# A change to a kernel

A Trainium2 kernel in Tile. Each change is traced through the code before it is run; then its result is given, and at the end why.

## The inputs

From the reference program:

~~~python
D_MODEL = 1024
BATCH = 1
SEQ = 256
DEPTH = 1
CHUNK = 64
N_MEM = 256
N_BRANCH = 4
MIX_W = D_MODEL // 2
CONV_WIDTH = 31
GLA_H = 4
GLA_DK = MIX_W // (2 * GLA_H)
GLA_DV = MIX_W // GLA_H
GLA_LOWRANK = 16
GLA_TAU = 16.0
SB_DH = 64
SB_H = MIX_W // SB_DH
SB_BLOCK = 128
LRU_BLOCKS = 8
LRU_BW = MIX_W // LRU_BLOCKS
LRU_CONV = 4
LRU_C = 8.0
MEM_H = 4
MEM_DH = D_MODEL // MEM_H
N_EXPERTS = 32
TOP_K = 4
MOE_FF = D_MODEL
SWIGLU_LIMIT = 7.0
SWIGLU_ALPHA = 1.702
MOE_BLOCK = 128
LN_EPS = 1e-5
DEEPNORM_ALPHA = (2 * DEPTH) ** 0.25
DEEPNORM_BETA = (8 * DEPTH) ** -0.25
IN_SIZES = (MIX_W, MIX_W,
            GLA_H * GLA_DK, GLA_H * GLA_DK, GLA_H * GLA_DV, GLA_H * GLA_DV, GLA_LOWRANK,
            SB_H * SB_DH, SB_H * SB_DH, SB_H * SB_DH,
            MIX_W, MIX_W,
            N_BRANCH * D_MODEL)
IN_COLS = sum(IN_SIZES)
SPLIT_POINTS = tuple(int(v) for v in np.cumsum(IN_SIZES)[:-1])
kernel_name = "hybrid_streaming_encoder_deepnorm_moe"
~~~

The reference program's inputs, by name, type and shape:

~~~text
x: float32 [1, 256, 1024]
mem: float32 [1, 256, 1024]
ln0_g: float32 [1024]
ln0_b: float32 [1024]
w_in: float32 [1, 1024, 9232]
b_in: float32 [1, 9232]
conv_a_w: float32 [1, 31, 512]
conv_a_b: float32 [1, 512]
ln_a_g: float32 [1, 512]
ln_a_b: float32 [1, 512]
gla_wa2: float32 [1, 16, 256]
gla_ba: float32 [1, 256]
gla_norm_g: float32 [1, 128]
conv_d_w: float32 [1, 4, 512]
conv_d_b: float32 [1, 512]
lru_wa: float32 [1, 8, 64, 64]
lru_ba: float32 [1, 512]
lru_wx: float32 [1, 8, 64, 64]
lru_bx: float32 [1, 512]
lru_lambda: float32 [1, 512]
w_branch: float32 [1, 4, 512, 1024]
w_out: float32 [1, 1024, 1024]
b_out: float32 [1, 1024]
ln1_g: float32 [1, 1024]
ln1_b: float32 [1, 1024]
ca_wq: float32 [1, 1024, 1024]
ca_wk: float32 [1, 1024, 1024]
ca_wv: float32 [1, 1024, 1024]
ca_wo: float32 [1, 1024, 1024]
ln2_g: float32 [1, 1024]
ln2_b: float32 [1, 1024]
router_w: float32 [1, 1024, 32]
router_b: float32 [1, 32]
moe_w1: float32 [1, 32, 1024, 2048]
moe_b1: float32 [1, 32, 2048]
moe_w2: float32 [1, 32, 1024, 1024]
moe_b2: float32 [1, 32, 1024]
ln3_g: float32 [1, 1024]
ln3_b: float32 [1, 1024]
~~~

## The kernel

This version passes the check below. Parts that the changes do not touch are left out, as marked.

~~~python
from contextlib import ExitStack
import concourse.bass as bass
import concourse.tile as tile
from concourse import mybir
from concourse._compat import with_exitstack
F32 = mybir.dt.float32
F32R = mybir.dt.float32r
BF16 = mybir.dt.bfloat16
I32 = mybir.dt.int32
AF = mybir.ActivationFunctionType
ALU = mybir.AluOpType
AX = mybir.AxisListType
ET = mybir.EngineType
PSUM = bass.MemoryType.PSUM
P = 128
D = 1024
T = 256
NT = 2
KD = 8
NE = 32
# ... lines 21 to 27 left out
ALPHA = 2.0 ** 0.25
# ... lines 29 to 41 left out
def hybrid_layer_kernel(ctx: ExitStack, tc: tile.TileContext, t, dbg=None):
    nc = tc.nc
    V, A, G, PE, S = nc.vector, nc.scalar, nc.gpsimd, nc.tensor, nc.sync
    ctx.enter_context(tc.manual_schedule())
    def dump(name, ap):
        if dbg and name in dbg:
            S.dma_start(dbg[name], ap)
    xrow = t["x"].rearrange("b (n p) d -> p (b n) d", p=P)
    cp = ctx.enter_context(tc.tile_pool(name="consts", bufs=1))
    slots = {}
    def open_ring(names, **kw):
        pool = ctx.enter_context(tc.tile_pool(name="ring_" + names[0], bufs=1, reuse_waits="tile", **kw))
        slots.update((n, pool) for n in names)
    def slot(where, shape, name, dt=F32):
        return slots[where].tile(shape, dt, tag=where, name=name)
    def hi_lo(where, name, n=2 * D):
        w = slot(where, [P, 2, n], name, F32R)
        return w[:, 0, :], w[:, 1, :]
    def by_k(pair):
        return tuple(a.rearrange("p (k t) -> p k t", k=KD) for a in pair)
    open_ring(["m", "raw0", "raw1", "W0", "W1", "W2"])
    pre = ctx.enter_context(ExitStack())
    pmm = pre.enter_context(tc.tile_pool(name="pmm", bufs=2, space=PSUM, reuse_waits="tile"))
    pax = pre.enter_context(tc.tile_pool(name="pax", bufs=2, space=PSUM, reuse_waits="tile"))
    pzs = ExitStack()
    pz = pzs.enter_context(tc.tile_pool(name="pz", bufs=4, space=PSUM, side="right", reuse_waits="tile"))
    br = pre.enter_context(ExitStack())
    bp = br.enter_context(tc.tile_pool(name="branch", bufs=1))
    xs = ctx.enter_context(ExitStack())
    xp = xs.enter_context(tc.tile_pool(name="xp", bufs=1, side="right"))
    xt = [xp.tile([P, D], F32, tag="xt", bufs=2, name=f"xt{i}") for i in range(NT)]
    for i in range(NT):
        S.dma_start(xt[i], xrow[:, i, :])
# ... lines 75 to 86 left out
    def aggr(pool, st, tag):
        mv = pool.tile([P, 2], F32, tag=tag + "mv", name=tag + "mv", bufs=2)
        V.bn_aggr(mv, st)
        rstd = pool.tile([P, 1], F32, tag=tag + "rs", name=tag + "rs", bufs=2)
        A.activation(rstd, mv[:, 1:2], AF.Sqrt, bias=eps)
        return mv[:, 0:1], rstd
# ... lines 93 to 95 left out
    def split(src, hi, lo):
        A.copy(hi, src)
        V.tensor_tensor(lo, src, hi.bitcast(F32), ALU.subtract)
    def mm3(out, wa, xa, ks, first=True, last=True):
        (wh, wl), (xh, xl) = wa, xa
        for i in ks:
            PE.matmul(out, wh(i), xh(i), start=first and i == ks[0], stop=False)
        for i in ks:
            PE.matmul(out, wh(i), xl(i), start=False, stop=False)
        for i in ks:
            PE.matmul(out, wl(i), xh(i), start=False, stop=last and i == ks[-1])
    class Unit:
        def __init__(self, src, k, c, run):
            self.src, self.k, self.c, self.run = src, k, c, run
            self.i = len(queue)
# ... lines 111 to 117 stand in the diff
            if self.i == 0:
                A.copy(hi[:, :D], self.raw[:, :D])
                V.tensor_copy(hi[:, D:], self.raw[:, D:])
                n = 2 * D
            else:
                A.copy(hi, self.raw)
            if n:
                G.tensor_tensor(lo[:, :n], self.raw[:, :n], hi.bitcast(F32)[:, :n], ALU.subtract)
# ... lines 126 to 131 stand in the diff
        for c in sorted(chains, key=lambda c: c is conv[0]):
            if c is conv[0] and heavy:
                heavy.pop()
                continue
            try:
                next(c)
            except StopIteration:
# ... lines 139 to 142 left out
    st_ = {"load": 0, "split": 0, "done": 0}
    def prime(nl, ns):
        while st_["load"] < min(nl, len(queue)):
            queue[st_["load"]].load()
            st_["load"] += 1
        while st_["split"] < min(ns, len(queue)):
            queue[st_["split"]].split()
            st_["split"] += 1
    def step(n=1):
        for _ in range(n):
            i = st_["done"]
# ... lines 154 to 156 left out
            r = queue[i].run(queue[i].w)
            next(r)
            advance()
            for _ in r:
                pass
            st_["done"] += 1
    def cm(ps, j, w, x, k, off=0):
# ... lines 164 to 173 stand in the diff
        pmi[0] += 1
        return pool.tile([P, 2, T], F32, tag=tag, name="ps_mm")
    def to_cm(xn, n, dst, g, b, alloc=None):
        for q in range(2):
            ps = alloc() if alloc else pax.tile([P, 4, P], F32, tag="ax", name="ps_tr")
            for j in range(4):
                k = 4 * q + j
                PE.transpose(ps[:, j, :], xn[:, k * P:(k + 1) * P], ident)
            for j in range(4):
                k = 4 * q + j
                o = dst[:, k, n * P:(n + 1) * P]
                if q:
                    V.tensor_scalar(o, ps[:, j, :], col(g, k), col(b, k), ALU.mult, ALU.add)
                else:
                    A.activation(o, ps[:, j, :], AF.Identity, bias=col(b, k), scale=col(g, k))
    wi = t["w_in"]
# ... lines 190 to 200 stand in the diff
        queue.append(Unit(wi[q], KD, 256, run))
    yh, yl = {}, {}
    gates = {}
    first_merge = []
    held = {}
    def eva_v(q):
        def f(ps):
            held["v", q] = ps
        return f
    def eva_g(q):
        def f(ps):
            sg = ttile(ap, 512, "a_sg").rearrange("p (b t) -> p b t", b=2)
            for j in range(2):
                c = 2 * q + j
                A.activation(sg[:, j, :], ps[:, j, :], AF.Sigmoid, bias=bias_col(512 + c * P))
                V.scalar_tensor_tensor(u[:, c, 30:286], held["v", q][:, j, :], bias_col(c * P), sg[:, j, :], ALU.add, ALU.mult)
        return f
    def ttile(pool, n, tag, bufs=None, dt=F32):
        return pool.tile([P, n], dt, tag=tag, name=tag, bufs=bufs)
# ... lines 220 to 225 left out
    for q in range(2):
        unit_in(q, eva_v(q))
        unit_in(2 + q, eva_g(q))
    prime(1, 0)
    S.dma_start(cols, t["cols"])
# ... lines 231 to 234 left out
    for n in range(NT):
        for j in range(2):
            V.bn_stats(sts[n][:, j, :], xt[n][:, j * 512:(j + 1) * 512])
        mr0.append(aggr(cp, sts[n], "l0"))
# ... lines 239 to 246 left out
    for q in range(2):
        sl = slice(4 * q, 4 * q + 4)
        V.tensor_tensor(hT[:, sl, :], hTf[:, sl, :], hTh[:, sl, :].bitcast(F32), ALU.subtract)
    A.activation(warm, eps, AF.Sigmoid)
    xs.close()
    bb = bp.tile([P, 2, 512], F32, name="bb")
# ... lines 253 to 281 left out
    def small_loads():
        S.dma_start(wlr, t["w_lr"])
        S.dma_start(wa2, t["gla_wa2"])
        S.dma_start(bb[:, 0, :], t["b_in"][0:1, 1536:2048].to_broadcast([P, 512]))
        S.dma_start(bb[:, 1, :], t["b_in"][0:1, 3600:4112].to_broadcast([P, 512]))
        for m in range(2):
            for par in range(2):
                S.dma_start(lru[par * 64:(par + 1) * 64, m], t[("lru_wa", "lru_wx")[m]].rearrange("(j q) c d -> q c j d", q=2)[par])
    ap = br.enter_context(tc.tile_pool(name="br_a", bufs=1))
# ... lines 291 to 293 left out
    def ysplit(n, src):
        yh[n] = ap.tile([P, 4, T], F32R, tag="yhi", bufs=2, name=f"yh{n}")
        yl[n] = ap.tile([P, 4, T], F32R, tag="ylo", bufs=2, name=f"yl{n}")
        split(src, yh[n], yl[n])
# ... lines 298 to 310 left out
    def chain_a():
# ... lines 312 to 315 left out
        V.tensor_tensor(ca, ca, ps_m[:, None, :].to_broadcast([P, 4, T]), ALU.subtract)
# ... lines 317 to 326 left out
        V.tensor_tensor(ca, ca, rs[:, None, :].to_broadcast([P, 4, T]), ALU.mult)
# ... lines 328 to 338 left out
    tcp = xc_.enter_context(tc.tile_pool(name="br_c", bufs=1, reuse_waits="tile"))
    qc, kc = b4(ttile(tcp, 4 * T, "qc")), b4(ttile(tcp, 4 * T, "kc"))
    vc = ttile(tcp, 1024, "vc").rearrange("p (n c) -> p n c", n=NT)
    def ec_q(q):
        def f(ps):
            for j in range(2):
                V.tensor_scalar(qc[:, 2 * q + j, :], ps[:, j, :], bias_col(2576 + q * 256 + j * P), 0.125, ALU.add, ALU.mult)
        return f
    def ec_k(q):
        def f(ps):
# ... lines 349 to 359 stand in the diff
        yl[2] = ap.tile([P, 4, T], F32R, tag="ylo", bufs=2, name="yl2")
        prev = None
        for hp in range(5):
            args, sps = [], []
            if hp < 4:
                for par in range(2):
                    rows = slice(par * 64, par * 64 + 64)
# ... lines 367 to 369 left out
                    args.append(arg)
                for arg in args:
# ... lines 372 to 374 left out
                    sps.append(ab)
            yield
            ws = []
            if prev is not None:
                for arg in prev:
                    w = ttile(tcp, 384, "c_w", 2)
                    A.activation(w, arg, AF.Exp)
                    ws.append(w)
# ... lines 383 to 395 left out
            if prev is not None:
                ps = pax.tile([P, T], F32, tag="ax", name="ps_yc")
                for par in range(2):
                    h = 2 * (hp - 1) + par
                    o = ps[par * 64:par * 64 + 64, :]
                    PE.matmul(o, vc[:, 0, h * 64:(h + 1) * 64], ws[par][:, 0:256], start=True, stop=False, skip_group_check=True)
                    PE.matmul(o[:, P:T], vc[:, 1, h * 64:(h + 1) * 64], ws[par][:, 256:384], start=False, stop=True, skip_group_check=True)
                split(ps, yh[2][:, hp - 1, :], yl[2][:, hp - 1, :])
# ... lines 404 to 406 left out
    tb = xs.enter_context(tc.tile_pool(name="br_b", bufs=1, side="right", reuse_waits="tile"))
    b16, e1, e2, e3 = (ttile(tb, 512, n) for n in ("b16", "e1", "e2", "e3"))
    qd, ki, ke = (b2_(ttile(tb, 512, n)) for n in ("qd", "ki", "ke"))
    vb = ttile(tb, 1024, "vb").rearrange("p (n c) -> p n c", n=NT)
    sil = b4(ttile(tb, 4 * T, "sil"))
    def chain_b0():
        split(wlr, wlr_hi, wlr_lo)
# ... lines 414 to 418 left out
        mm3(ps_l, (lambda i: lrh[:, i, :], lambda i: lrl[:, i, :]), (lambda i: hTh[:, i, :], lambda i: hT[:, i, :]), range(KD))
# ... lines 420 to 426 left out
        for j in range(2):
            sl = slice(j * T, (j + 1) * T)
            V.tensor_scalar(e1[:, sl], ps_x[:, j, :], col("gba", j), 0.0, ALU.add, ALU.min)
            A.activation(e2[:, sl], ps_x[:, j, :], AF.Abs, bias=col("gba", j))
        A.activation(e2, e2, AF.Exp, scale=-1.0)
        A.activation(e2, e2, AF.Ln, bias=1.0)
# ... lines 433 to 437 left out
        V.tensor_tensor(e3.rearrange("p (c s) -> p c s", s=64), b3[:, :, 63:64].to_broadcast([P, 8, 64]), b3, ALU.subtract)
        A.activation(e1, b16, AF.Exp, scale=1.0 / 16.0)
        A.activation(e2, b16, AF.Exp, scale=-1.0 / 16.0)
        A.activation(e3, e3, AF.Exp, scale=1.0 / 16.0)
    def eb_q(ps):
        for j in range(2):
            V.scalar_tensor_tensor(qd[:, j, :], ps[:, j, :], bias_col(1024 + j * P), e1[:, j * T:(j + 1) * T], ALU.add, ALU.mult)
        chains.append(chain_b())
    def eb_k(ps):
# ... lines 447 to 457 stand in the diff
                c = 2 * q + j
                A.activation(sil[:, c, :], ps[:, j, :], AF.Sigmoid, bias=bias_col(2048 + c * P))
            for j in range(2):
                c = 2 * q + j
                V.scalar_tensor_tensor(sil[:, c, :], ps[:, j, :], bias_col(2048 + c * P), sil[:, c, :], ALU.add, ALU.mult)
        return f
    sil_ready = []
    def chain_b():
        yield
        yield
        st = ttile(tb, 8 * P, "st").rearrange("p (n h t) -> p n h t", n=NT, h=4)
        G.memset(st, 0.0)
        for par in range(2):
            ps = pax.tile([P, 4, P], F32, tag="ax", name="ps_st")
            rows = slice(par * 64, (par + 1) * 64)
            for n in range(NT):
                for j in range(2):
                    tk = slice(n * P, (n + 1) * P)
                    PE.matmul(ps[:, 2 * n + j, :], ki[rows, j, tk], qd[rows, j, tk], start=True, stop=True)
            for n in range(NT):
                for j in range(2):
                    V.copy_predicated(st[:, n, 2 * j + par, :], cmask, ps[:, 2 * n + j, :])
# ... lines 480 to 482 left out
        ps = pax.tile([P, 4, P], F32, tag="ax", name="ps_ke")
# ... lines 484 to 491 left out
        for c in range(3):
            ps = pax.tile([P, 2, P], F32, tag="ax", name="ps_kv")
            n, rows = c // 2, slice((c % 2) * 64, (c % 2) * 64 + 64)
            for h in range(4):
                PE.matmul(ps[(h % 2) * 64:(h % 2) * 64 + 64, h // 2, :], ket[rows, n, h // 2, (h % 2) * 64:(h % 2) * 64 + 64],
                          vb[rows, n, h * P:(h + 1) * P], start=True, stop=True, skip_group_check=True)
# ... lines 498 to 505 left out
        for n in range(NT):
            for par in range(2):
                hr = slice(par * 64, par * 64 + 64)
                ps = pax.tile([P, 2, P], F32, tag="ax", name="ps_o")
                for j in range(2):
                    h = 2 * j + par
                    PE.matmul(ps[:, j, :], st[:, n, h, :], vb[:, n, h * P:(h + 1) * P], start=True, stop=False,
# ... lines 513 to 533 left out
        G.tensor_tensor(obf, obf, ms[:, :, None].to_broadcast([P, 8, P]), ALU.mult)
# ... lines 535 to 539 left out
        yb = b4(ttile(tb, 4 * T, "st"))
        for n in range(NT):
            ps = psum().rearrange("p a (b c) -> p (a b) c", c=P)
# ... lines 543 to 549 left out
    td = xs.enter_context(tc.tile_pool(name="br_d", bufs=1, side="right", reuse_waits="tile"))
# ... lines 551 to 555 left out
        def f(ps):
            for j in range(2):
                A.activation(xd[:, 2 * q + j, 3:259], ps[:, j, :], AF.Identity, bias=bias_col(4112 + q * 256 + j * P))
        return f
    def ed_g(q):
        def f(ps):
            for j in range(2):
                A.activation(gl[:, 2 * q + j, :], ps[:, j, :], AF.Gelu_apprx_tanh, bias=bias_col(4624 + q * 256 + j * P))
            if q == 1:
                gl_ready.append(1)
        return f
    gl_ready = []
    def chain_d():
# ... lines 569 to 578 left out
        A.activation(l_e, l_e, AF.Exp, scale=-1.0)
# ... lines 580 to 595 left out
        t2 = xd2.enter_context(tc.tile_pool(name="br_d2", bufs=1, reuse_waits="tile"))
        dr, di, th = (b4(ttile(t2, 4 * T, n)) for n in ("d_r", "d_i", "d_th"))
        ri = (dr, di)
        for m in range(2):
            for q in range(2):
                ps = psum()
                for j in range(2):
                    c = 2 * q + j
                    for par in range(2):
                        rows = slice(par * 64, (par + 1) * 64)
# ... lines 606 to 621 left out
        heavy.append(1)
        V.scalar_tensor_tensor(th, di, 1.0, th, ALU.add, ALU.mult)
        A.activation(th, th, AF.Sqrt, scale=-1.0)
# ... lines 625 to 627 left out
        heavy.append(1)
# ... lines 629 to 636 left out
        heavy.append(1)
# ... lines 638 to 641 left out
        heavy.append(1)
        ysplit(3, th)
    def unit_gate(n, q):
        def run(w):
            ps = psum()
            cm(ps, 0, w, hx, KD)
            yield
            cm(ps, 1, w, hx, KD)
            g = ap.tile([P, 2, T], F32, tag="gate", name="gate", bufs=4)
            gates[n, q] = g
            for j in range(2):
                A.activation(g[:, j, :], ps[:, j, :], AF.Sigmoid, bias=bias_col(5136 + n * D + q * 256 + j * P))
        queue.append(Unit(wi[20 + 4 * n + q], KD, 256, run))
    def unit_wb(n, hf, first):
        def run(w):
            for qq in range(2):
                ps = psum()
                for j in range(2):
                    cm(ps, j, w, (yh[n], yl[n]), 4, off=256 * qq)
                if qq == 0:
                    yield
                q = 2 * hf + qq
                g = gates[n, q]
                m = merged[:, 2 * q:2 * q + 2, :]
                if first:
                    V.tensor_tensor(m, ps, g, ALU.mult)
                else:
                    V.tensor_tensor(g, ps, g, ALU.mult)
                    G.tensor_tensor(m, m, g, ALU.add)
        queue.append(Unit(t["w_branch"][2 * n + hf], 4, 512, run))
    chains_c_done = []
# ... lines 673 to 681 stand in the diff
        unit_in(16 + q, ed_x(q))
    for q in range(2):
        unit_in(8 + q, eb_r(q))
    for q in range(2):
        unit_in(18 + q, ed_g(q))
    for i, n in enumerate((2, 1, 3, 0)):
        if n == 0:
# ... lines 689 to 697 left out
    NMIX = len(queue)
    def until(n):
        step(n - st_["done"])
# ... lines 701 to 703 left out
    chains.append(chain_b0())
# ... lines 705 to 707 left out
    chains.append(conv[0])
    until(7)
    chains.append(chain_c())
    until(16)
    chains.append(chain_d())
    until(18)
    sil_ready.append(1)
# ... lines 715 to 719 left out
    pm4 = pm4s.enter_context(tc.tile_pool(name="pm4", bufs=4, space=PSUM, side="right", reuse_waits="tile"))
# ... lines 721 to 728 left out
    small = ExitStack()
    p3 = small.enter_context(tc.tile_pool(name="p3", bufs=1, side="right", reuse_waits="tile"))
    def bcast(name):
        o = p3.tile([P, D], F32, tag="bcast", name="bc_" + name, bufs=4)
        S.dma_start(o, t[name].rearrange("(o d) -> o d", o=1).to_broadcast([P, D]))
        return o
# ... lines 735 to 741 stand in the diff
        g0, b0, bo = bcast("ln0_g"), bcast("ln0_b"), bcast("b_out")
        for q in range(4):
            yield
            yield
            sl = slice(2 * q, 2 * q + 2)
            split(mf[:, sl, :], mTh[:, sl, :], mTl[:, sl, :])
# ... lines 748 to 753 left out
        for n in range(NT):
            yield
            V.scalar_tensor_tensor(h[:, n, :], h[:, n, :], ALPHA, bo, ALU.mult, ALU.add)
    def unit_k(q):
        def run(w):
            ps = psum()
            cm(ps, 0, w, mx, KD)
            yield
# ... lines 762 to 778 stand in the diff
            cm(ps, 0, w, h1x, KD)
            yield
            cm(ps, 1, w, h1x, KD)
# ... lines 782 to 796 stand in the diff
            (lambda i: w[0][:, i, :], lambda i: w[1][:, i, :]), ks, first, last)
    def eva_o(q, n, ps):
        sl = slice(q * 256, (q + 1) * 256)
        V.scalar_tensor_tensor(h[:, n, sl], h[:, n, sl], ALPHA, ps, ALU.mult, ALU.add)
        V.bn_stats(st2[n][:, q, :], h[:, n, sl])
    def unit_o(q):
        def run(w):
            ps = [psum()[:, 0, :] for _ in range(NT)]
            if q == 0:
                half(ps[0], 0, w, range(6), True, False)
                yield
                half(ps[1], 1, w, range(6), True, False)
                for n in range(NT):
                    half(ps[n], n, w, range(6, 8), False, True)
                    eva_o(q, n, ps[n])
            elif q == 1:
                for n in range(NT):
                    half(ps[n], n, w, range(8), True, True)
                    eva_o(q, n, ps[n])
                    if n == 0:
                        yield
            elif q == 2:
                w2 = (w, queue[st_["done"] + 1].w)
                pss = (ps, [psum()[:, 0, :] for _ in range(NT)])
                half(pss[0][0], 0, w2[0], range(8), True, True)
                eva_o(2, 0, pss[0][0])
                h_in(0, 0, 4)
                half(pss[1][0], 0, w2[1], range(8), True, True)
                eva_o(3, 0, pss[1][0])
                ln2_stats(0)
                yield
                h_in(1, 0, 4)
                half(pss[0][1], 1, w2[0], range(8), True, True)
                eva_o(2, 1, pss[0][1])
                h_in(0, 4, 8)
                half(pss[1][1], 1, w2[1], range(4), True, False)
                logits(0, 0, 8)
                logits(1, 0, 4)
                h_in(1, 4, 6)
                half(pss[1][1], 1, w2[1], range(4, 8), False, True)
                ln2_norm(0)
                choice[0] = choose(0)
                eva_o(3, 1, pss[1][1])
                h_in(1, 6, 8)
                ln2_stats(1)
                place(0)
                logits(1, 4, 6)
                logits(1, 6, 8)
# ... lines 845 to 859 stand in the diff
    chains.append(chain_mem())
    until(NMIX)
    assert not chains, chains
    dump("merged", merged)
# ... lines 864 to 870 stand in the diff
    kT = slot("k", [P, KD, T], "kT")
    vm = slot("v", [P, NT, D], "vm")
    big = ["E", "X", "W1", "W2", "W0", "A"]
    small_ = ["f", "k", "m", "raw0", "raw1", "v", "n", "b"]
    taken = [0, 0]
    def next_slot(is_small):
# ... lines 877 to 881 left out
    for kind in GROUPS:
        groups.append([(free_ranks[c].pop(0), c) for c in KINDS[kind]])
# ... lines 884 to 894 left out
    w1, w2, index, gb3 = [[] for _ in range(NE)], [[] for _ in range(NE)], {}, []
# ... lines 896 to 904 left out
    def load_experts(n):
        while loaded[0] < min(n, len(stream)):
# ... lines 907 to 909 left out
            rows = slice(k * 256, (k + 1) * 256)
            if which == 0:
                w = slot(where, [P, 2, 2 * D], "w1")
                S.dma_start(w, expert_rows("moe_w1", r, rows).rearrange("(p j) c -> p j c", j=2))
                w1[r].append(w)
            elif which == 2:
                w = slot(where, [P, 2, 2 * D], "gb3")
                for j in range(2):
                    S.dma_start(w[:, j, :D], t["ln3_" + "gb"[j]].rearrange("(o d) -> o d", o=1).to_broadcast([P, D]))
                gb3.append(w)
            else:
                w = slot(where, [P, 2, D], "w2")
                S.dma_start(w, expert_rows("moe_w2", r, rows).rearrange("(p j) c -> p j c", j=2))
                w2[r].append(w)
    def pairs(ws):
        return lambda k: ws[k // 2][:, k % 2, :]
    def feature_tile(f0, k):
        f = f0 + k // 2 * 256 + k % 2
        return slice(f, f + 255, 2)
    rwf, rwg = (p3.tile([P, KD, NE], F32, name=n) for n in ("rw", "rwg"))
    rb = p3.tile([P, NE], F32, name="rb")
    rsum = p3.tile([NE, 2], F32, name="rsum")
    rgb = p3.tile([P, 2, NE], F32, name="rgb")
    gb2 = slot("b", [P, 2, D], "gb2")
    gb2p = rt.tile([P, 2, KD // 2, 2], F32, name="gb2p")
    b1f = slot("E", [96, 2 * D], "b1f")
    tri = p3.tile([P, P], BF16, name="tri")
    onesb = p3.tile([P, P], BF16, name="onesb")
    ones32 = p3.tile([P, NE], F32, name="ones32")
    iota = rt.tile([P, T + FB], F32, name="iota")
    aident = rt.tile([P, P], F32, name="aident")
    b12 = rt.tile([P, 2 * D], BF16, name="b12")
# ... lines 942 to 944 left out
    tie = p3.tile([P, NE + 1], F32, name="tie")
    ecol = p3.tile([P, 2], BF16, name="ecol")
    caps = p3.tile([1, NE], F32, name="caps")
    def chain_const():
        S.dma_start(rwf, t["router_w"])
        S.dma_start(rb, t["router_b"].rearrange("(o d) -> o d", o=1).to_broadcast([P, NE]))
        for j in range(2):
            S.dma_start(gb2[:, j, :], t["ln2_" + "gb"[j]].rearrange("(o d) -> o d", o=1).to_broadcast([P, D]))
            S.dma_start(gb2p[:, j], t["ln2_" + "gb"[j]].rearrange("(k p j) -> p k j", p=P, j=2))
        o = _COLS["ln2g"]
        G.tensor_tensor(rwg, rwf, cols[:, o:o + KD, None].to_broadcast([P, KD, NE]), ALU.mult)
# ... lines 956 to 961 left out
        G.affine_select(out=aident, in_=aident, compare_op=ALU.not_equal, fill=ALPHA, base=0, pattern=[[-1, P]],
# ... lines 963 to 966 left out
        for j in range(4):
            rows = slice(32 * j, 32 * j + 32)
# ... lines 969 to 981 left out
        for j in range(3):
            S.dma_start(b1f[32 * j:32 * j + 32, :], t["moe_b1"])
        yield
        yield
        ps = pax.tile([NE, 2], F32, tag="ax", name="ps_rs")
# ... lines 987 to 989 left out
        for rows in (96, 64, 32):
            for q in range(2):
                yield
                sl = slice(q * D, (q + 1) * D)
                A.copy(b1s[:rows, sl], b1f[:rows, sl])
                if rows > 32:
                    V.tensor_tensor(b1f[:rows - 32, sl], b1f[:rows - 32, sl], b1s[:rows - 32, sl], ALU.subtract)
        S.dma_start(b2, t["moe_b2"])
        ps = pax.tile([P, 2, NE], F32, tag="ax", name="ps_rgb")
        for j in range(2):
            PE.matmul(ps[:, j, :], rsum[:, j:j + 1].to_broadcast([NE, P]), ident[:NE, :NE], start=True, stop=True)
        V.tensor_scalar(rgb[:, 0, :], ps[:, 0, :], -1.0, None, ALU.mult)
        V.tensor_tensor(rgb[:, 1, :], ps[:, 1, :], rb, ALU.add)
    chains.append(chain_const())
    step(5)
    h1x = by_k(hi_lo("A", "h1T_hl"))
    hf = slot("f", [P, KD, T], "h1T_f")
    g1, b1 = bcast("ln1_g"), bcast("ln1_b")
    def chain_ln1():
        mr = [aggr(p3, st1[n], "l1") for n in range(NT)]
# ... lines 1010 to 1015 left out
        for q in range(2):
            sl = slice(4 * q, 4 * q + 4)
            split(hf[:, sl, :], h1x[0][:, sl, :], h1x[1][:, sl, :])
# ... lines 1019 to 1022 left out
    chains.append(chain_ln1())
    step(3)
    qT = slot("m", [P, KD, T], "qT")
    v_done = []
    oT = []
    def chain_att(hd):
        yield
        pr = p3.tile([P, NT, T], F32, tag="pr", name="pr", bufs=4)
        ps = pax.tile([P, NT, T], F32, tag="ax", name="ps_sc")
# ... lines 1032 to 1034 left out
        mx_ = p3.tile([P, NT], F32, tag="mx", name="mx", bufs=2)
        sm = p3.tile([P, NT], F32, tag="sm", name="sm", bufs=2)
        V.tensor_reduce(mx_, ps, AX.X, ALU.max, negate=True)
# ... lines 1038 to 1040 left out
        V.tensor_tensor(pr, pr, sm[:, :, None].to_broadcast([P, NT, T]), ALU.mult)
        while hd not in v_done:
            yield
        pt = p3.tile([P, 2, T], F32, tag="pt", name="pt", bufs=2)
        ps = pax.tile([P, 2, T], F32, tag="ax", name="ps_pt")
# ... lines 1046 to 1050 left out
        if not oT:
            oT.extend(by_k(hi_lo("A", "oT_hl")))
        ps = pax.tile([P, 2, T], F32, tag="ax", name="ps_ov")
        for j in range(2):
            for m in range(2):
                PE.matmul(ps[:, j, :], vm[:, m, (2 * hd + j) * P:(2 * hd + j + 1) * P], pt[:, m, :], start=m == 0, stop=m == 1)
        sl = slice(2 * hd, 2 * hd + 2)
        split(ps, oT[0][:, sl, :], oT[1][:, sl, :])
    step(4)
# ... lines 1060 to 1066 stand in the diff
    def ln2_stats(n):
        mv = p3.tile([P, 2], F32, tag="l2mv", name="l2mv", bufs=2)
        V.bn_aggr(mv, st2[n])
        rstd = p3.tile([P, 1], F32, tag="l2rs", name="l2rs", bufs=2)
        A.activation(rstd, mv[:, 1:2], AF.Sqrt, bias=eps)
        mr2[n] = (mv[:, 0:1], rstd)
    def ln2_norm(n):
        mean, rstd = mr2[n]
        nmr = p3.tile([P, 1], F32, tag="l2nm", name="l2nm", bufs=2)
        V.reciprocal(rstd, rstd)
        V.tensor_scalar(nmr, mean, rstd, -1.0, ALU.mult, ALU.mult)
        A.activation(h[:, n, :], h[:, n, :], AF.Identity, bias=nmr, scale=rstd)
    def h_in(n, k0, k1):
        ps = psum().rearrange("p a (b c) -> p (a b) c", c=P)
        for k in range(k0, k1):
            PE.transpose(ps[:, k - k0, :], h[:, n, k * P:(k + 1) * P], ident)
        A.copy(h2T[0][:, k0:k1, n * P:(n + 1) * P], ps[:, :k1 - k0, :])
# ... lines 1084 to 1090 left out
    mskb4 = p3.tile([P, NT, 4 * NE], BF16, name="mskb")
# ... lines 1092 to 1096 left out
    def r(nm, w=NE):
        return p3.tile([P, w], F32, tag="r_" + nm, name="r_" + nm, bufs=2)
# ... lines 1099 to 1115 left out
        A.activation(ex, lg, AF.Exp, bias=ng)
        return ex
    def place(n):
        ps = pax.tile([P, NE], F32, tag="ax", name="ps_pos")
# ... lines 1120 to 1135 left out
    pacc = ctx.enter_context(tc.tile_pool(name="pacc", bufs=1, space=PSUM, side="right", reuse_waits="tile"))
# ... lines 1137 to 1140 left out
    def onehot(sg, key, group):
        for n in range(NT):
            c0 = 0
            for cap in sorted({c for _, c in group}, reverse=True):
                rs = [r for r, c in group if c == cap]
                w = len(rs) * cap
                V.tensor_tensor(sg[:, n, c0:c0 + w].rearrange("p (e s) -> p e s", s=cap),
                                iota[:, None, :cap].to_broadcast([P, len(rs), cap]),
                                key[:, n, rs[0]:rs[-1] + 1, None].to_broadcast([P, len(rs), cap]), ALU.is_equal)
                c0 += w
            yield
        yield
    def gather_mm(pss, sg, w, ns=range(NT)):
        for k, n in [(k, n) for k in range(KD) for n in ns]:
            PE.matmul(pss[k // 4][:, k % 4 * w:(k % 4 + 1) * w], h[:, n, feature_tile(0, k)], sg[:, n, :w],
                      start=n == 0 and k % 4 == 0, stop=n == NT - 1, skip_group_check=True)
    def gather_out(pss, xg, w):
        for i in range(2):
            (V.tensor_copy if i else A.copy)(xg[:, 4 * i:4 * i + 4, :w], pss[i][:, :4 * w].rearrange("p (k s) -> p k s", k=4))
    sg0 = rt.tile([P, NT, P], F32, tag="sg2", name="sg2")
    def onehot0(n):
        V.tensor_tensor(sg0[:, n, :].rearrange("p (e s) -> p e s", s=FB), iota[:, None, :FB].to_broadcast([P, 2, FB]),
                          key[:, n, AHEAD[0]:AHEAD[1] + 1:AHEAD[1] - AHEAD[0], None].to_broadcast([P, 2, FB]), ALU.is_equal)
# ... lines 1164 to 1168 left out
    for n in range(NT):
        if n:
            place(n)
        G.tensor_copy(mskb4[:, n, NE:].rearrange("p (j e) -> p j e", j=3), mskb[:, n, None, :].to_broadcast([P, 3, NE]))
    onehot0(1)
    ex0, ex1 = [exps(n, *choice[n]) for n in range(NT)]
    krow = p3.tile([P, NE + 1], F32, name="krow")
    rank = p3.tile([P, 1], F32, name="rank")
    ps = pax.tile([P, NE + 1], F32, tag="ax", name="ps_cnt")
# ... lines 1178 to 1186 left out
    ps = pax.tile([P, 2 * NE], F32, tag="ax", name="ps_ord")
# ... lines 1188 to 1192 left out
    over = p3.tile([1, NE], F32, name="over")
    novr = p3.tile([1, 1], F32, name="novr")
# ... lines 1195 to 1207 left out
    mp = ctx.enter_context(tc.tile_pool(name="moe", bufs=1, side="right", reuse_waits="tile"))
    xg = mp.tile([P, KD, P], F32, name="xg")
    ph = ctx.enter_context(tc.tile_pool(name="ph", bufs=1, space=PSUM, reuse_waits="tile"))
    py = ctx.enter_context(tc.tile_pool(name="py", bufs=2, space=PSUM, reuse_waits="tile"))
    def one_bank(shape, name):
        return py.tile(shape, F32, tag="y", name=name)
    def two_banks(name):
        ps = ph.tile([P, 2, 512], F32, tag="h", name=name)
        return [ps[:, i, :] for i in range(2)]
    for k in range(KD):
        o, ps = xg[:, k, :], acc[1][k // 4][:, k % 4 * P:(k % 4 + 1) * P]
# ... lines 1219 to 1226 left out
        ps = one_bank([P, 2 * T], "ps_kgT")[96:]
# ... lines 1228 to 1232 left out
        ps = one_bank([P, 2, NT, NE], "ps_kg")
# ... lines 1234 to 1244 left out
    def up(r, cap, x, weight, hp_=None):
        if hp_ is None:
            hp_ = [one_bank([P, 512], "ps_h") for _ in range(2)] if cap == 128 else []
            hp_ += two_banks("ps_h")
        mi = [(m, i) for m in range(2) for i in range(2)]
        for m, i in mi:
            c = (2 * m + i) * 512
            PE.matmul(up_out(cap, hp_, m, i), sel[:96, r:r + 1].to_broadcast([96, cap]), b1s[:, c:c + 512],
# ... lines 1253 to 1260 left out
    def swiglu(cap, hp_, act):
        for i in range(2 if cap == 128 else 1):
            rows = slice(0, 128 if cap > 32 else 64)
# ... lines 1264 to 1287 left out
    def scatter(r, cap, off, tag):
        m = P // cap
        sg = mp.tile([P, NT, P], F32, tag="sc", name="sc")
        for n in range(NT):
            V.tensor_scalar(sg[:, n].rearrange("p (a s) -> p a s", a=m), iota[:, None, off:off + cap].to_broadcast([P, m, cap]),
                            key[:, n, r:r + 1], gate[:, n, r:r + 1], ALU.is_equal, ALU.mult)
        ps = one_bank([P, NT, P], "ps_sc")
# ... lines 1295 to 1299 left out
    def down(cap, at, weight, tag="y"):
        ps = [one_bank([P, 512], "ps_y") for _ in range(2 if cap == 128 else 1)]
        for k in range(KD):
            w = weight(k)
            for q in range(2):
                if cap == 128:
                    o = ps[q]
                elif cap == 64:
# ... lines 1308 to 1312 left out
        y = mp.tile([P, D if tag == "y" else 512], F32, tag=tag, name=tag)
# ... lines 1314 to 1319 left out
    def combine(cap, y, sc, last=False):
        for n in range(NT):
            for q in range(2):
                if cap == 128:
                    a, b = sc[:, n, :], y[:, q * 512:(q + 1) * 512]
                else:
                    rows = slice(q * 64, q * 64 + 64)
                    a, b = sc[rows, n, :], y[rows, :512]
                PE.matmul(acc[n][q], a, b, start=False, stop=last, skip_group_check=True)
    act0 = mp.tile([P, D], F32, name="act0")
    def more_tokens():
        some = [ET.PE, ET.Activation, ET.DVE, ET.SP]
        n_over = nc.values_load(order[0:1, 2 * NE:], engines=some, min_val=0, max_val=NE)
        with tc.If(n_over > 0, preferred_fallthrough_block=False):
            for r in range(NE):
                n_r = nc.values_load(order[0:1, NE + r:NE + r + 1], engines=some, min_val=0, max_val=T)
                with tc.If(n_r > CAPS[r], preferred_fallthrough_block=False):
                    e = nc.values_load(order[0:1, r:r + 1], engines=[ET.Activation], min_val=0, max_val=NE - 1) if r else None
                    def weights(name, c):
                        loads = {}
                        def weight(k):
                            if k // 2 not in loads:
                                w = loads[k // 2] = slot(spare, [P, 2, 2 * D], "w")
                                rows = expert_rows(name, r, slice(k // 2 * 256, k // 2 * 256 + 256), e)
# ... lines 1344 to 1346 left out
                    for off in range(CAPS[r], T, FB):
                        sg = mp.tile([P, NT, P], F32, tag="sc", name="sg1")
                        for n in range(NT):
                            V.tensor_tensor(sg[:, n, :FB], iota[:, off:off + FB], key[:, n, r:r + 1].to_broadcast([P, FB]),
                                            ALU.is_equal)
                        pss = two_banks("ps_g")
                        gather_mm(pss, sg, FB)
                        xo = at_tile(FB, "ao")
                        gather_out(pss, xo, FB)
                        ho = up(r, FB, xo, weights("moe_w1", 2 * D), [one_bank([P, 512], "ps_ho") for _ in range(2)])
# ... lines 1357 to 1360 left out
                        combine(FB, down(FB, at, weights("moe_w2", D), "yo"), so)
    eps3 = mp.tile([P, 1], F32, name="eps3")
    firsts, place_in = {}, {}
    for gi, g in enumerate(groups):
        c0 = 0
        for r, c in g:
            place_in[r] = slice(c0, c0 + c)
            c0 += c
        firsts[g[-1][0]] = gi + 1
    bias2_left = [1, 0]
    for i in range(NE):
        r, cap = units[i]
        pr, pcap = units[i - 1] if i else (None, 0)
        last = i == NE - 1
# ... lines 1375 to 1379 left out
        if last:
# ... lines 1381 to 1383 left out
        if i and (cap == 128 or last):
            sc = scatter(pr, pcap, 0, "ta")
        if last:
            y = down(pcap, at, pairs(w2[pr]))
        hp_ = up(r, cap, xg[:, :, place_in[r]], pairs(w1[r]))
        if i and cap != 128 and not last:
# ... lines 1390 to 1392 left out
        if last:
            sc_last = scatter(r, cap, 0, "sg2")
        swiglu(cap, hp_, act0)
        if last:
            combine(pcap, y, sc)
        if last:
            A.activation(eps3, eps, AF.Sqrt)
        if i and not last:
            y = down(pcap, at, pairs(w2[pr]))
# ... lines 1402 to 1405 left out
        if nxt:
            pss = two_banks("ps_g")
            w = sum(c for _, c in nxt)
            gather_mm(pss, sg2, w)
            gather_out(pss, xg, w)
        at = transpose_act(cap, act0, at_tile(cap, "at"))
        if i and not last:
# ... lines 1413 to 1415 left out
    combine(cap, down(cap, at, pairs(w2[r])), sc_last, True)
    g3, b3_ = gb3[0][:, 0, :D], gb3[0][:, 1, :D]
    orow = t["out"].rearrange("b (n p) d -> p (b n) d", p=P)
    r = slot(result, [P, NT, D], "r")
    st = [mp.tile([P, 2, 6], F32, name=f"l3st{n}") for n in range(NT)]
    mr = []
    def sl(q):
        return slice(q * 512, (q + 1) * 512)
    def stats(n, q):
        V.bn_stats(st[n][:, q, :], acc[n][q])
        if q:
            mr.append(aggr(mp, st[n], "l3"))
    def centre(n, q):
        V.scalar_tensor_tensor(r[:, n, sl(q)], acc[n][q], mr[n][0], g3[:, sl(q)], ALU.subtract, ALU.mult)
    def scale(n, q):
        o = r[:, n, sl(q)]
        if q == 0:
            V.scalar_tensor_tensor(o, o, mr[n][1], b3_[:, sl(q)], ALU.mult, ALU.add)
        else:
            A.mul(o, o, mr[n][1])
            G.tensor_tensor(o, o, b3_[:, sl(q)], ALU.add)
    def store(n, q):
        S.dma_start(orow[:, n, sl(q)], r[:, n, sl(q)])
# ... lines 1439 to 1456 left out
def _tiles(np, w, cols):
    k, n = w.shape
    a = w.reshape(k // P, P, n // cols, cols).transpose(2, 1, 0, 3)
    return np.ascontiguousarray(a).reshape(n // cols, P, k // P * cols)
def _layout(inputs):
# ... lines 1462 to 1474 left out
    out = {
# ... lines 1476 to 1480 left out
        "w_out": _tiles(np, i["w_out"][0], 256), "ca_wq": _tiles(np, i["ca_wq"][0], 256),
        "ca_wk": _tiles(np, i["ca_wk"][0], 256), "ca_wv": _tiles(np, i["ca_wv"][0], 256),
        "ca_wo": _tiles(np, i["ca_wo"][0], 256),
# ... lines 1484 to 1487 left out
        **{f"ln{l}_{c}": i[f"ln{l}_{c}"][0] for l in (1, 2, 3) for c in "gb"},
    }
    return {k: np.ascontiguousarray(v) for k, v in out.items()}
_OUTS = [("out", (1, T, D), "float32")]
def kernel(**inputs):
# ... lines 1493 to 1497 left out
    for name, a in _layout(inputs).items():
        arrays[f"in_{name}"] = a
        aps[name] = nc.dram_tensor(f"in_{name}", a.shape, mybir.dt.from_np(a.dtype), kind="ExternalInput").ap()
    for name, shape, dtype in _OUTS:
        aps[name] = nc.dram_tensor(name, shape, mybir.dt.from_np(np.dtype(dtype)), kind="ExternalOutput").ap()
# ... lines 1503 to 1506 left out
~~~

## The check

Each version is built for the chip and then run in the instruction-level simulator with its race detector on. The run must end, and the outputs must be finite and agree with the reference within bounds. A version can fail by a data race, a semaphore race, a deadlock, NaN or inf, wrong values, a read of memory that it has not written, or a refusal by the build. The simulator fills memory that was never written with NaN and refuses most reads of bytes that still belong to an earlier tile. Tile gives a tile its slot at its first write; tiles of one tag take their slots in the order in which the code first writes them, while other ready work may be reordered; a deadlock over slots is found when the kernel is built.

## Change 1, to the kernel above

~~~diff
--- before.py
+++ after.py
@@ -111,7 +111,8 @@
         def load(self):
             where = "m" if self.i == 2 else f"raw{(self.i - (self.i > 2)) % 2}"
             self.raw = slot(where, [P, self.k * self.c], "w_f")
-            S.dma_start(self.raw, self.src)
+            raw = self.raw.rearrange("p (q n) -> p q n", q=self.k) if len(self.src.shape) == 3 else self.raw
+            S.dma_start(raw, self.src)
         def split(self):
             hi, lo = hi_lo(f"W{self.i % 3}", "w_hl")
             n = self.k * self.c * POOL_PART // 16
@@ -126,6 +127,12 @@
             if n < self.k * self.c:
                 V.tensor_tensor(lo[:, n:], self.raw[:, n:], hi.bitcast(F32)[:, n:], ALU.subtract)
             self.w = tuple(a.rearrange("p (k c) -> p k c", k=self.k) for a in (hi, lo))
+    class Wide(Unit):
+        def __init__(self, w, u, half, run):
+            super().__init__(w[2 * u:2 * u + 2, :, half * D:(half + 1) * D].rearrange("q p n -> p q n"), 2, D, run)
+        def split(self):
+            super().split()
+            self.w = tuple(a.rearrange("p q (k c) -> p k q c", k=4) for a in self.w[:2])
     queue = []
     chains, conv, heavy = [], [None], []
     def advance():
@@ -164,10 +171,26 @@
         sl = slice(off + j * P, off + (j + 1) * P)
         mm3(ps[:, j, :], (lambda i: w[0][:, i, sl], lambda i: w[1][:, i, sl]),
             (lambda i: x[0][:, i, :], lambda i: x[1][:, i, :]), range(k))
-    def tm(ps, n, w, x, k):
-        sl = slice(n * P, (n + 1) * P)
-        mm3(ps[:, n, :], (lambda i: x[0][:, i, sl], lambda i: x[1][:, i, sl]),
-            (lambda i: w[0][:, i, :], lambda i: w[1][:, i, :]), range(k))
+    def unit_wide(w, u, x, f):
+        ps = []
+        def part(n, w, half):
+            sl = slice(n * P, (n + 1) * P)
+            mm3(ps[n], (lambda i: x[0][:, 4 * half + i, sl], lambda i: x[1][:, 4 * half + i, sl]),
+                (lambda i: w[0][:, i], lambda i: w[1][:, i]), range(4), half == 0, half == 1)
+        def first(w):
+            ps.extend(psum() for _ in range(NT))
+            for n in range(NT):
+                part(n, w, 0)
+                if n == 0:
+                    yield
+        def second(w):
+            for n in range(NT):
+                part(n, w, 1)
+                f(u, n, ps[n].rearrange("p b t -> p (b t)"))
+                if n == 0:
+                    yield
+        queue.append(Wide(w, u, 0, first))
+        queue.append(Wide(w, u, 1, second))
     pms, pmi = [(pz, "z")], [0]
     def psum():
         pool, tag = pms[pmi[0] % len(pms)]
@@ -190,11 +213,11 @@
     hT = bp.tile([P, KD, T], F32R, name="hT_lo")
     hTh = bp.tile([P, KD, T], F32R, name="hT_hi")
     hx = (hTh, hT)
-    def unit_in(q, f, token_major=False):
+    def unit_in(q, f):
         def run(w):
             ps = psum()
             for j in range(2):
-                (tm if token_major else cm)(ps, j, w, hx, KD)
+                cm(ps, j, w, hx, KD)
                 if j == 0:
                     yield
             f(ps)
@@ -349,11 +372,8 @@
             for j in range(2):
                 A.activation(kc[:, 2 * q + j, :], ps[:, j, :], AF.Identity, bias=bias_col(3088 + q * 256 + j * P))
         return f
-    def ec_v(q):
-        def f(ps):
-            V.tensor_tensor(vc[:, :, q * 256:(q + 1) * 256], ps,
-                            bb[:, 1:2, q * 256:(q + 1) * 256].to_broadcast([P, 2, 256]), ALU.add)
-        return f
+    def ec_v(u, n, ps):
+        V.tensor_tensor(vc[:, n, :], ps, bb[:, 1, :], ALU.add)
     zm = zmask.rearrange("p a b -> p (a b)")
     def chain_c():
         yh[2] = ap.tile([P, 4, T], F32R, tag="yhi", bufs=2, name="yh2")
@@ -447,11 +467,8 @@
         for j in range(2):
             V.scalar_tensor_tensor(ki[:, j, :], ps[:, j, :], bias_col(1280 + j * P), e2[:, j * T:(j + 1) * T], ALU.add, ALU.mult)
             V.scalar_tensor_tensor(ke[:, j, :], ps[:, j, :], bias_col(1280 + j * P), e3[:, j * T:(j + 1) * T], ALU.add, ALU.mult)
-    def eb_v(q):
-        def f(ps):
-            V.tensor_tensor(vb[:, :, q * 256:(q + 1) * 256], ps,
-                            bb[:, 0:1, q * 256:(q + 1) * 256].to_broadcast([P, 2, 256]), ALU.add)
-        return f
+    def eb_v(u, n, ps):
+        V.tensor_tensor(vb[:, n, :], ps, bb[:, 0, :], ALU.add)
     def eb_r(q):
         def f(ps):
             for j in range(2):
@@ -673,9 +690,8 @@
     for q in range(2):
         unit_in(10 + q, ec_q(q))
         unit_in(12 + q, ec_k(q))
-        unit_in(14 + q, ec_v(q), True)
-    for q in range(2):
-        unit_in(6 + q, eb_v(q), True)
+    unit_wide(wi[14:16], 0, hx, ec_v)
+    unit_wide(wi[6:8], 0, hx, eb_v)
     unit_in(5, eb_k)
     unit_in(4, eb_q)
     for q in range(2):
@@ -735,7 +751,7 @@
     mf = slot("f", [P, KD, T], "memT_f")
     mx = mTh, mTl = by_k(hi_lo("X", "memT_hl"))
     h = slot("h", [P, NT, D], "h")
-    st1 = [p3.tile([P, 4, 6], F32, tag="st", bufs=4, name=f"st1{n}") for n in range(NT)]
+    st1 = [p3.tile([P, 2, 6], F32, tag="st1", bufs=2, name=f"st1{n}") for n in range(NT)]
     def chain_mem():
         S.dma_start(mf, t["memT"])
         S.dma_start(h, xrow)
@@ -762,17 +778,10 @@
             cm(ps, 1, w, mx, KD)
             A.copy(kT[:, 2 * q:2 * q + 2, :], ps)
         queue.append(Unit(t["ca_wk"][q], KD, 256, run))
-    def unit_out(q):
-        def run(w):
-            sl = slice(q * 256, (q + 1) * 256)
-            ps = psum()
-            tm(ps, 0, w, merged_x, KD)
-            yield
-            tm(ps, 1, w, merged_x, KD)
-            for n in range(NT):
-                V.tensor_tensor(h[:, n, sl], h[:, n, sl], ps[:, n, :], ALU.add)
-                V.bn_stats(st1[n][:, q, :], h[:, n, sl])
-        queue.append(Unit(t["w_out"][q], KD, 256, run))
+    def eva_out(u, n, ps):
+        sl = slice(u * 512, (u + 1) * 512)
+        V.tensor_tensor(h[:, n, sl], h[:, n, sl], ps, ALU.add)
+        V.bn_stats(st1[n][:, u, :], h[:, n, sl])
     def unit_q(q):
         def run(w):
             ps = psum()
@@ -782,15 +791,10 @@
             A.activation(qT[:, 2 * q:2 * q + 2, :], ps, AF.Copy, scale=0.0625)
             chains.append(chain_att(q))
         queue.append(Unit(t["ca_wq"][q], KD, 256, run))
-    def unit_v(q):
-        def run(w):
-            ps = psum()
-            tm(ps, 0, w, mx, KD)
-            yield
-            tm(ps, 1, w, mx, KD)
-            V.tensor_copy(vm[:, :, q * 256:(q + 1) * 256], ps)
-            v_done.append(q)
-        queue.append(Unit(t["ca_wv"][q], KD, 256, run))
+    def eva_v1(u, n, ps):
+        V.tensor_copy(vm[:, n, u * 512:(u + 1) * 512], ps)
+        if n == 1:
+            v_done.extend((2 * u, 2 * u + 1))
     def half(ps, n, w, ks, first, last):
         sl = slice(n * P, (n + 1) * P)
         mm3(ps, (lambda i: oT[0][:, i, sl], lambda i: oT[1][:, i, sl]),
@@ -845,15 +849,16 @@
             else:
                 yield
         queue.append(Unit(t["ca_wo"][q], KD, 256, run))
+    merged_x = []
     unit_k(0)
-    for q in range(4):
-        unit_out(q)
+    for u in range(2):
+        unit_wide(t["w_out"], u, merged_x, eva_out)
     for q in range(1, 4):
         unit_k(q)
     for q in range(4):
         unit_q(q)
-    for q in range(4):
-        unit_v(q)
+    for u in range(2):
+        unit_wide(t["ca_wv"], u, mx, eva_v1)
     for q in range(4):
         unit_o(q)
     chains.append(chain_a())
@@ -864,7 +869,7 @@
     br.close()
     open_ring(["k", "v", "A", "E", "b"])
     rt = ctx.enter_context(tc.tile_pool(name="routing", bufs=1, reuse_waits="tile"))
-    merged_x = by_k(hi_lo("A", "merged_hl"))
+    merged_x.extend(by_k(hi_lo("A", "merged_hl")))
     for q in range(4):
         sl = slice(2 * q, 2 * q + 2)
         split(merged[:, sl, :], merged_x[0][:, sl, :], merged_x[1][:, sl, :])
@@ -1060,7 +1065,7 @@
     load_experts(2)
     step(4)
     load_experts(3)
-    st2 = [p3.tile([P, 4, 6], F32, tag="st", bufs=4, name=f"st2{n}") for n in range(NT)]
+    st2 = [p3.tile([P, 4, 6], F32, tag="st", bufs=2, name=f"st2{n}") for n in range(NT)]
     scr = p3.tile([P, 1], F32, name="scr")
     h2T = [None]
     mr2, choice, ps_lg = {}, {}, {}
~~~

### Trace

1. The hunks, in order.
- `Unit.load`: a 3-D source makes `raw` a `[P, q, n]` view. Slots "m", raw0, raw1.
- `Wide`: source is two 256-column weight tiles, one K half; `w` becomes `[P,4,2,256]`.
- `tm` goes; `unit_wide` queues two units that share two PSUM tiles from `psum()`.
- `unit_in` loses token-major. `ec_v`, `eb_v` become `(u, n, ps)` evictions into `vc`, `vb`.
- Queue order: q10, k12, q11, k13, then wide wi[14:16], wide wi[6:8].
- `st1` becomes `[P,2,6]`, tag "st1", bufs 2; `st2` keeps tag "st", bufs 2.
- `unit_out` becomes `eva_out`; `unit_v` becomes `eva_v1`, which extends `v_done` by two heads.
- `merged_x` is an empty list, filled later by `extend`.

2. `Wide` shapes. `_tiles` gives `[tile, P, 8*256]`, with k outer in the row. Columns 0:1024 of a tile are k 0..3, and 1024:2048 are k 4..7. The source is `[128,2,1024]`; `raw` is `[128,2048]` viewed as (q=2, n=1024). `split` gives k*c = 2048 as before, `self.w` as `[P,2,1024]`, then "p q (k c) -> p k q c" gives `[P,4,2,256]`. `w[0][:, i]` is `[P,2,256]`, 512 moving columns with a unit innermost step. That is the moving maximum in the Trainium skill's "TensorE: Matmul & The Clock Gate". The contraction pairs `x[..., 4*half+i, ...]` with tile k = 4*half+i, which is right. Dim 0 alone steps partitions. Layout is sound.

3. Accumulation over two units. `ps[n]` is `[P,2,256]` F32, 2048 bytes, one bank. Half 0, i=0 has start True; half 1, i=3 of the third loop has stop True. Does another group clear the bits between the halves? "PSUM — Partial Sum Buffer" says a first matmul clears only its own bank and quadrants. Each psum tile fills a bank, so another live tile's start cannot reach it. The first two slots are held over one more unit; pz has 4. At the first pair, units 8 and 9 hold two. How many `psum()` calls the unseen chain lines make is not shown, and the later `pms` lines are left out; no finding rests on it.

4. Queue count. Before: 4 + 6 + 2 + 2 = 14 units ahead of `ed_x`. After: 4 + 4 + 2 + 2 + 2 = 14. Second part: k0 + 4 out + 3 k + 4 q + 4 v + 4 o before; k0 + 2*2 + 3 + 4 + 2*2 + 4 after. `step(5)`, `step(3)`, `step(4)`, `step(4)` still end at the same kinds.

5. `merged_x`: the lambdas read `x[0]` at run time. The extend stands after `until(NMIX)` and before `step(5)`, so it is filled when unit NMIX+1 runs. `by_k` gives two entries. Closed by `merged_x.extend(...)`.

6. `st1`: u=0 and u=1 write columns 0 and 1, each over 512 elements; the xt statistics use the same width and the same `[:, j, :]` form. Both are written within `step(5)`, before `chain_ln1` aggregates. `st1` and `st2` no longer share a tag, with two buffers each. Nothing is wrong here.

7. `chain_c` against the new order. `until(7)` now ends after q11; the chain starts in unit 7's `advance()`. hp=0 scores use c=0, from q10 and k12. With only the printed `yield` per hp, the trips are: unit 7 hp0 scores, unit 8 hp1 scores, unit 9 the first `vc` matmuls. In unit 9, `second` has run only `f(u, 0, ...)`, while the matmul reads `vc[:, 1, ...]` also; `f(u, 1, ...)` comes after the `advance()`. That would be an unwritten read. Lines 383 to 395 and 404 to 406 are left out and may hold another `yield`, which would move the read to unit 10 or later. This stays possible, not certain.

8. `vb`: units 10 and 11 write it whole. `chain_b` is appended in `eb_q` at unit 13, so its reads come later. Fine. The bias `bb` slices match: 1 for `vc`, 0 for `vb`, 512 columns each.

9. `v_done` against `chain_att`. By the printed lines `step` runs `next(r)`, then `advance()`, then the rest of the unit, so a head released at a unit's end moves on only in the next unit. The old timeline: v0 releases head 0; v1's advance runs head 0; v2's head 1; v3's head 2; o0's head 3. That is why `unit_o(0)` issues `half(ps[0], 0, w, range(6), True, False)` before its `yield` and k 6, 7 after it: heads 0..2 fill `sl = slice(2 * hd, 2 * hd + 2)`, k 0..5.

10. The new timeline. Wide u=0 first: no release. u=0 second: n=0 copy, `yield`, advance (nothing released), n=1 copy, `v_done.extend((0, 1))`. u=1 first: its advance runs heads 0 and 1, so `oT` k 0..3 are written. u=1 second: n=0 copy, `yield`, advance (heads 2 and 3 still in `while hd not in v_done`), n=1 copy, `v_done.extend((2, 3))`. Unit o0: `next(r)` traces `half(ps[0], 0, w, range(6), ...)` on `oT[0][:, i, sl]` and `oT[1][:, i, sl]` for i = 0..5. Only 0..3 have been written.

11. Could an extra advance stand between the wide v unit and o0, in left-out lines? An extra advance there that finished head 3 before o0 in the passing code would have made the range(6) split pointless. No printed line between `step(4)` and the o units calls `advance`. The `unit_o` body is not altered by the diff. Could a dependency save it? Head 2's `split(ps, oT[0][:, sl, :], ...)` is traced after the read, so Tile orders it behind the read (WAR), not before it.

12. What do those bytes hold? `oT` comes from `slot("A", ...)`, the single-slot tag that held `merged_hl` and then `h1T_hl`. `oT_hl` took the slot at head 0's write. k 4 and 5 of both halves carry nothing of `oT_hl`; they are older tile bytes. The simulator refuses such a read. `oT` itself exists, so no Python error comes first, and no wait cycle arises since the read has no missing producer to wait for.

13. Other new operands: `V.tensor_copy` and `V.tensor_tensor` read one PSUM tensor and one SBUF tensor at most, fp32, which is legal. `eva_out` writes `h` in place at identical addresses.

14. Weighing. The certain fault on the printed lines is unit o0 reading `oT` k 4..5 before head 2 writes them. The possible one, `vc[:, 1]` read in unit 9, would come earlier and is also a read of unwritten memory. Both give the same class. Remaining doubt lies in unseen lines. The forecast is a refused read of unwritten or stale bytes.

Verdict before the run: it reads memory that it has not written, or goes out of bounds (chance of passing: 7 in 100).

### Result

The version read memory that it had not written, or went out of bounds.

~~~text
RuntimeError: Attempt to read data for sbuf tensor oT_hl_4192 (id: 290) accessed memory that's potentially conflicting with
  - h1T_hl_3583 (line 56, id: 245)
~~~

## Trying a fix

Steps 10 and 12 found this: `oT_hl_4192` is `oT`, and the conflicting `h1T_hl_3583` is its predecessor in slot "A". The first `half` must stop at `range(4)`, with k 4 to 7 following the `yield`, so the wide v units stay whole.

~~~diff
--- before.py
+++ after.py
@@ -808,9 +808,9 @@
             ps = [psum()[:, 0, :] for _ in range(NT)]
             if q == 0:
-                half(ps[0], 0, w, range(6), True, False)
+                half(ps[0], 0, w, range(4), True, False)
                 yield
-                half(ps[1], 1, w, range(6), True, False)
+                half(ps[1], 1, w, range(4), True, False)
                 for n in range(NT):
-                    half(ps[n], n, w, range(6, 8), False, True)
+                    half(ps[n], n, w, range(4, 8), False, True)
                     eva_o(q, n, ps[n])
             elif q == 1:
~~~

Heads 0 and 1 fill k 0 to 3 before unit o0; its `advance()` then finishes heads 2 and 3, both released, before any read of k 4 to 7. No tile, slot or unit is added, and each group keeps one start and one stop. The remaining risks are a second fault later in the run, and a changed order of sums that could tip a routing choice; neither looks likely. Chance of passing: 87 in 100.

The patched version passed the check.

The pass confirms that heads 2 and 3 finish in unit o0's `advance()` and that k 4 to 7 may be read after it; the patched version was not run on a chip. This cures the fault and keeps every wide unit. `ps[0]` and `ps[1]` each move k 4 and 5 to the later group; by the code only `ps[0]` needed this, since the first `half` of `ps[1]` already follows the `yield`. By the code, moving the `yield` of `second` behind `f(u, 1, ...)` would likely mend it too.

## Why change 1 failed

A read of a tile whose bytes nothing has written yet gets no dependency on a write traced after it, so Tile cannot hold it back. Before the change, `unit_v` released one head per unit, and the advances of v1, v2 and v3 had run heads 0 to 2 before the first output unit asked for `range(6)`.

By the code, a chip would multiply old `h1T` values into `h`: wrong numbers, not run.

The trace in hindsight. Steps 9 to 12 decided it: the release timeline, k 0..3 written against `range(6)`, and the older bytes in slot "A". Recounted, 14 units stand ahead of `ed_x` both before and after.

Step 7 left open a read of `vc[:, 1, ...]` in unit 9, resting on left-out lines. The patched version changes neither that eviction nor that queue order, and it passes, so the doubt is most likely settled as no fault. Step 3's doubt about unseen `psum()` calls is settled in the same way. Step 11 inferred from the old `range(6)` that no hidden advance finishes a just released head before o0's first read; the message bears this out.

To carry over. When a change regroups units that release work for generator chains, recount which advance runs each released chain, and compare what has been written by then with the index range that each consumer reads, before and after its yields.
